# A change to a kernel

A Trainium2 kernel in raw Bass. Each change is traced through the code before it is run; then its result is given, and at the end why.

## The inputs

From the reference program:

~~~python
D_MODEL = 2048
BATCH = 1
SEQ = 256
DEPTH = 2
CHUNK = 64
GDN_HEADS = 8
GDN_HEAD_DIM = 128
GDN_WIDTH = GDN_HEADS * GDN_HEAD_DIM
GDN_CONV = 4
CONV_WIDTH = 1024
CONV_KERNEL = 31
ATT_HEADS = 8
ATT_KV_HEADS = 2
ATT_HEAD_DIM = 128
ATT_WIDTH = ATT_HEADS * ATT_HEAD_DIM
ATT_KV_WIDTH = ATT_KV_HEADS * ATT_HEAD_DIM
IDX_HEADS = 8
IDX_HEAD_DIM = 64
TOPK_MAX = 256
QBLOCK = 128
REL_BUCKETS = 32
REL_MAX_DIST = 128
N_BRANCH = 3
EPS = 1e-6
IN_SPLITS = (3 * GDN_WIDTH, GDN_WIDTH, GDN_HEADS, GDN_HEADS, 2 * CONV_WIDTH, CONV_WIDTH,
             ATT_WIDTH, ATT_KV_WIDTH, ATT_KV_WIDTH, ATT_WIDTH, IDX_HEADS * IDX_HEAD_DIM,
             IDX_HEAD_DIM, IDX_HEADS, N_BRANCH * D_MODEL)
N_IN = sum(IN_SPLITS)
kernel_name = 'hybrid_gdn_conformer_dsa_trunk'
_drawn_inputs = setup_inputs
def setup_inputs(seed: int = 0) -> dict:
    key = jax.random.key(seed)
    ks = jax.random.split(key, 24)
    d = D_MODEL
    def nrm(k, shape, scale):
        return jax.random.normal(k, shape, jnp.float32) * scale
    return {
        'x': nrm(ks[0], (BATCH, SEQ, d), 1.0),
        'c': nrm(ks[1], (BATCH, d), 1.0),
        'rel_bias': nrm(ks[2], (REL_BUCKETS, ATT_HEADS), 0.5),
        'w_ada': nrm(ks[3], (DEPTH, d, 3 * d), 0.5 * d ** -0.5),
        'b_ada': nrm(ks[4], (DEPTH, 3 * d), 0.02),
        'norm_g': 1.0 + nrm(ks[5], (DEPTH, d), 0.02),
        'w_in': nrm(ks[6], (DEPTH, d, N_IN), d ** -0.5),
        'b_gate': nrm(ks[7], (DEPTH, N_BRANCH * d), 0.02),
        'conv_a_w': nrm(ks[8], (DEPTH, GDN_CONV, 3 * GDN_WIDTH), GDN_CONV ** -0.5),
        'a_log': jnp.log(jax.random.uniform(ks[9], (DEPTH, GDN_HEADS), jnp.float32, 1.0, 16.0)),
        'dt_bias': -4.0 + nrm(ks[10], (DEPTH, GDN_HEADS), 0.5),
        'gdn_norm_g': 1.0 + nrm(ks[11], (DEPTH, GDN_HEAD_DIM), 0.02),
        'w_proj_a': nrm(ks[12], (DEPTH, GDN_WIDTH, d), GDN_WIDTH ** -0.5),
        'conv_b_w': nrm(ks[13], (DEPTH, CONV_KERNEL, CONV_WIDTH), CONV_KERNEL ** -0.5),
        'conv_b_b': nrm(ks[14], (DEPTH, CONV_WIDTH), 0.02),
        'ln_b_g': 1.0 + nrm(ks[15], (DEPTH, CONV_WIDTH), 0.02),
        'ln_b_b': nrm(ks[16], (DEPTH, CONV_WIDTH), 0.02),
        'w_proj_b': nrm(ks[17], (DEPTH, CONV_WIDTH, d), CONV_WIDTH ** -0.5),
        'q_norm_g': 1.0 + nrm(ks[18], (DEPTH, ATT_HEAD_DIM), 0.02),
        'k_norm_g': 1.0 + nrm(ks[19], (DEPTH, ATT_HEAD_DIM), 0.02),
        'w_proj_c': nrm(ks[20], (DEPTH, ATT_WIDTH, d), ATT_WIDTH ** -0.5),
        'w_out': nrm(ks[21], (DEPTH, d, d), d ** -0.5),
    }
def setup_inputs(seed=0):
    import zlib
    import numpy as np
    out = dict(_drawn_inputs(seed))
    spreads = {}
    factors = {'rel_bias': 4.21,
     'b_ada': 3.475,
     'norm_g': 7.317,
     'b_gate': 8.0,
     'gdn_norm_g': 8.0,
     'conv_b_b': 8.0,
     'ln_b_g': 8.0,
     'ln_b_b': 8.0,
     'q_norm_g': 8.0,
     'k_norm_g': 8.0}
    for name, (base, spread) in spreads.items():
        noise = np.random.default_rng([zlib.crc32(name.encode()), seed]).standard_normal(out[name].shape)
        drawn = base * np.exp(spread * noise) if base else spread * noise
        out[name] = jnp.asarray(drawn.astype(out[name].dtype))
    for name, factor in factors.items():
        out[name] = (out[name] * factor).astype(out[name].dtype)
    return out
~~~

## The kernel

This version passes the check below. Parts that the changes do not touch are left out, as marked.

~~~python
from contextlib import ExitStack
import math
import numpy as np
import concourse.bass as bass
from concourse import mybir
F32 = mybir.dt.float32
F32R = mybir.dt.float32r
ALU = mybir.AluOpType
ACT = mybir.ActivationFunctionType
AX = mybir.AxisListType
P = 128
D = 2048
T = 256
# ... lines 14 to 21 left out
CW = 1024
CT = CW // P
# ... lines 24 to 47 left out
G_PR = CT // HK
# ... lines 49 to 52 left out
for _n, _s in (("norm_g", KT), ("b_ada", 3 * KT), ("conv_a", 24 * TAPS_A),
               ("conv_b", CT * TAPS_B), ("conv_bb", CT), ("ln_g", CT), ("ln_b", CT), ("gdn_g", 1), ("q_g", 1),
# ... lines 55 to 60 left out
for _n, _s in (("ident", P), ("ones", P), ("tri", P), ("blk", P), ("unit", CHUNK), ("above", CHUNK),
# ... lines 62 to 65 left out
def constants():
# ... lines 67 to 74 left out
    put("ones", np.ones((P, P), np.float32))
# ... lines 76 to 101 left out
def trunk(nc, xt, cvec, rel_bias, w_ada, w_in, w_pa, w_pb, w_pc, w_out, b_gate, params, consts, hot, out):
    ctx = ExitStack()
    with ctx:
        base = 16512
        def sb(name, kb, shape, dt=F32, off=0):
            return nc.alloc_sbuf_tensor_at(name, [P] + list(shape), dt, offset=base + int(kb * 1024) + off)
# ... lines 108 to 131 left out
        gt2 = tiny("gt2", [TT, HEADS])
        ea = tiny("ea", [HEADS])
        gc = tiny("gc", [2, TT, HEADS])
        beg = tiny("beg", [TT, HEADS])
        kde = tiny("kde", [TT, HEADS])
        elast = tiny("elast", [HEADS, NCH])
        top8 = tiny("top8", [8])
        mx = tiny("mx", [HEADS])
        ssum = tiny("ssum", [HEADS])
        rbt = tiny("rbt", [HEADS])
        epsb = tiny("epsb", [3])
        rq = tiny("rq", [HEADS * TT])
        gbias = sb("gbias", 92, [GW])
        gate = sb("gate", 94, [TT, GW])
        merged = sb("merged", 98, [KT, T])
        mtok = sb("mtok", 98, [TT, D])
        yh = sb("yh", 114, [CT, T], F32R)
        yl = sb("yl", 122, [CT, T], F32R)
        qkv = sb("qkv", 130, [24, T])
        qg, kdec, uu = qkv[:, 0:8, :], qkv[:, 8:16, :], qkv[:, 16:24, :]
        aT = sb("aT", 154, [HEADS, TT, CHUNK])
        wT = sb("wT", 162, [HEADS, TT, P])
        pad = TAPS_B - 1
        upad = sb("upad", 170, [CT, pad + T])
        ub = sb("ub", 179, [CT, T])
        qk = sb("qk", 98, [10, T])
        ki = sb("ki", 108, [T])
        vt = sb("vt", 109, [TT, T])
        score = sb("score", 111, [T])
        madd = sb("madd", 113, [T])
        qi = sb("qi", 114, [4, T])
        bias = sb("bias", 118, [3 * HEADS * P])
        sqk = sb("sqk", 146, [10, T])
        probs = sb("probs", 154, [HEADS, T])
        rl = sb("rl", 162, [HEADS, T])
        pt = sb("pt", 162, [TT, HEADS, P])
        oc = sb("oc", 170, [CT, T])
        mraw = sb("mraw", 187, [KT, MISC])
        mh = sb("mh", 187, [KT, MISC], F32R, KT * MISC * 4)
        ml = sb("ml", 187, [KT, MISC], F32R, 2 * KT * MISC * 4)
        mrow = sb("mrow", 205, [T])
        glt = sb("glt", 162, [4, T])
        cacc = sb("cacc", 192, [4, T])
        ctan = sb("ctan", 196, [4, T])
        zs = [sb("zs0", 187, [CT, T]), sb("zs1", 195, [CT, T])]
        zt = sb("zt", 203, [4, T])
        zsc = sb("zsc", 98, [CT, T])
        ztc = sb("ztc", 114, [4, T])
        nsq = [sb("nsq0", 195, [4, T]), sb("nsq1", 199, [4, T])]
        kn = sb("kn", 187, [2, T])
        vs = sb("vs", 191, [2, T])
        vb = sb("vb", 193, [2, TT, P])
        kbg = sb("kbg", 195, [2, TT, P])
        nn = sb("nn", 197, [4, CHUNK])
        tm = sb("tm", 199, [4, CHUNK])
        um = sb("um", 201, [4, CHUNK])
        xm = sb("xm", 205, [4, CHUNK])
        ns = sb("ns", 205, [4, CHUNK])
        gb = sb("gb", 205, [4, P])
        dd = sb("dd", 199, [4, CHUNK])
        egr = sb("egr", 203, [4, P])
        state = sb("state", 187, [HEADS, P])
        vnew = [sb("vnew0", 191, [HEADS, P]), sb("vnew1", 94, [HEADS, P])]
        osq = sb("osq", 138, [CT, T])
# ... lines 196 to 201 stand in the diff
        acc = sb("acc", 170, [2, D])
        rst = sb("rst", 146, [T])
        hotsb = sb("hotsb", 114, [2 * T])
        rbb = sb("rbb", 116, [4, P])
        stage = sb("stage", 118, [STAGES, 2 * T])
        ps = nc.alloc_psum_tensor("ps", [P, 8, 512], F32)
        pb = [ps[:, 4 + n, :] for n in range(4)]
        rstp = ps[:, 5, T:2 * T]
        skew = nc.dram_tensor("skew", (HEADS, P, 2 * T), F32, kind="Internal").ap()
        x1 = nc.dram_tensor("x1", (P, KT * T), F32, kind="Internal").ap()
        sems = {}
        def sem(name):
            if name not in sems:
                sems[name] = ctx.enter_context(nc.semaphore(name))
            return sems[name]
        def c_(name, at=0, n=None):
            o, s = CON[name]
            return con[:, o + at:o + at + (n or s)]
        ident, ones = c_("ident"), c_("ones")
        def p_(layer, name, at=0, n=None):
            o, s = PAR[name]
            return par[:, layer, o + at:o + at + (n or s)]
        def spread(ap, at, shape):
            return ap.unsqueeze(at).broadcast_to(shape)
        raw_landed = [sem(f"raw_landed{n}") for n in range(RING)]
        gemm_free = [sem("gemm_free0"), sem("gemm_free1")]
        ada_landed = [sem(f"ada_landed{n}") for n in range(4)]
        mod_landed = [sem(f"mod_landed{n}") for n in range(2)]
        wi = w_in.rearrange("l (k p) n -> l p k n", p=P)
        wa = w_ada.rearrange("l (k p) n -> l p k n", p=P)
        wo = w_out.rearrange("l (k p) n -> l p k n", p=P)
        wp = {"a": w_pa.rearrange("l (k p) n -> l p k n", p=P), "b": w_pb.rearrange("l (k p) n -> l p k n", p=P),
              "c": w_pc.rearrange("l (k p) n -> l p k n", p=P)}
        GATE = {"a": 0, "b": 1, "c": 2}
        SHIFT, SCALE, GATING = 0, 1, 2
        def merged_ps(q):
            return ps[:, MERGED_B[q]:MERGED_B[q] + 2, :].rearrange("p b (c t) -> p (b c) t", t=T)
        TURN = G_IN + G_PR
        UNIT_A, UNIT_W = 4, 3
        ADA_SIDE = 2
        NORM = (2, 0, 1, 3)
        SCALE_SIDE = UNIT_A + 3 * UNIT_W - 1
        SCALE_AT = {(0, 1): (4, 5), (1, 0): (6, 7), (1, 1): (8, 9), (2, 0): (10, 11), (2, 1): (12, 13),
                    (3, 0): (14,), (3, 1): (15,)}
        def mod_units(layer):
            first = layer * 3 * KT
            return first, first + KT, first + 2 * KT
        def turn_units(layer, br, last):
            if br == "b":
                part = (layer, GATING, UNIT_A) if not last else (layer + 1, SHIFT, 0)
            elif br == "a":
                part = (layer + 1, SHIFT, UNIT_A) if not last else (layer + 1, SCALE, 0)
            return part if br != "c" and part[0] < DEPTH else None
        CONV_EARLY, CONV_MISC = 23, 16
        MOD_T, MERGED_T = 14, 4
        MERGED_B = (0, 4, 6, 2)
        PREP_K, PREP_QK, INV_T0 = 2, 6, 8
        INV_X = [10, 13, 16, 19, 22]
        INV_Y = [11, 14, 17, 20, 23]
        HALF = CHUNK // 2
        CHUNKS = (slice(0, CHUNK), slice(CHUNK, 2 * CHUNK))
        def halves(ap, level, upper):
            w = 1 << level
            if len(ap.shape) == 2:
# ... lines 266 to 426 left out
        def _(act):
# ... lines 428 to 447 left out
            def bias_row(h):
                A.activation(rbb[0:BUCKETS, h % 4], ones[0:BUCKETS, :], ACT.Copy, scale=rbt[0:BUCKETS, h:h + 1]
# ... lines 450 to 468 left out
            for layer in range(DEPTH):
# ... lines 470 to 674 left out
                act.wait_ge(sem("ln_var"), L1)
# ... lines 676 to 692 left out
                tanh_half(lnt[:], ub[:]).then_inc(sem("yb_tanh"), 1)
# ... lines 694 to 698 left out
                A.copy(yh[:], ub[:]).then_inc(sem("yh_ready"), 1)
# ... lines 700 to 745 left out
        def _(pe):
            M = nc.tensor
            def three(o, ls, rs, last, start):
                (lh, ll), (rh, rr) = ls, rs
                M.matmul(o, lh, rh, start=start, stop=False, skip_group_check=True)
                M.matmul(o, lh, rr, start=False, stop=False, skip_group_check=True)
                return M.matmul(o, ll, rh, start=False, stop=last, skip_group_check=True)
# ... lines 753 to 798 left out
            def sum_squares(layer, q, half=None):
                pe.wait_ge(sem("sq_ready"), 4 * layer + q + 1 + (half or 0))
                for kt in range(4 * q + 2 * (half or 0), 4 * q + (4 if half is None else 2 * half + 2)):
                    mm = M.matmul(pb[1][:, 0:T], ones, merged[:, kt], start=kt == 0, stop=kt == KT - 1)
# ... lines 803 to 805 left out
            for h in range(HEADS):
# ... lines 807 to 809 left out
                M.matmul(ps[:, h % 4, :], rbb[0:BUCKETS, h % 4], hotsb[0:BUCKETS, :], start=True, stop=True
# ... lines 811 to 813 left out
            def ada_sum(q):
                pe.wait_ge(sem("ada_summed"), q + 1)
                for part in (SHIFT, SCALE):
                    for j in range(4 * q, 4 * q + 4):
                        mm = M.matmul(pb[2][:, part * KT + j:part * KT + j + 1], acc[:, part, j * P:(j + 1) * P],
                                      ones[:, 0:1], start=True, stop=True)
                mm.then_inc(sem("ada_turned"), 1)
            def mod_sum(part, half):
                for j in range(KT):
                    mm = M.matmul(pb[0][:, part * KT + j:part * KT + j + 1], acc[:, half, j * P:(j + 1) * P],
                                  ones[:, 0:1], start=True, stop=True)
# ... lines 825 to 827 left out
            for layer in range(DEPTH):
# ... lines 829 to 865 left out
                def turn_misc():
                    pe.wait_ge(sem("mrow_ready"), L1)
                    for tt in range(TT):
                        mm = M.transpose(pb[1][:, tt * MISC:(tt + 1) * MISC], mrow[0:MISC, tt * P:(tt + 1) * P],
                                         c_("ident", 0, MISC)[0:MISC, :])
                    mm.then_inc(sem("misc_turned"), 1)
                def qk_sums():
                    pe.wait_ge(sem("sqk_ready"), L1)
                    for h in range(HEADS):
                        for tt in range(TT):
                            M.matmul(pb[2][:, h * TT + tt:h * TT + tt + 1], sqk[:, h, tt * P:(tt + 1) * P],
                                     ones[:, 0:1], start=True, stop=True)
                    M.matmul(pb[3], ones, sqk[:, 8:10].rearrange("p c t -> p (c t)"), start=True, stop=True
                             ).then_inc(sem("qk_ss"), 1)
                qk_sums()
                def index_scores(qb):
# ... lines 882 to 889 left out
                    for h in range(IH):
                        r = slice(64 * (h % 2), 64 * (h % 2) + 64)
                        o = pb[2 * (h % 2) + h // 4][:, (h // 2 % 2) * T:(h // 2 % 2) * T + keys]
                        mm = M.matmul(o, qi[r, h // 2, qb * P:(qb + 1) * P], ki[r, 0:keys], start=True, stop=True)
                    mm.then_inc(sem("idx_done"), 1)
                def logits(qb):
# ... lines 896 to 898 left out
                    if qb == 0:
                        pe.wait_ge(sem("g_ready"), L1)
                        for n, m in enumerate(("tri", "blk")):
                            M.matmul(pb[0][:, P + n * 16:P + n * 16 + 16], c_(m),
                                     gdec[:].rearrange("p a h -> p (a h)"), start=True, stop=True)
                    for h in range(HEADS):
                        o = pb[h // 2][:, (h % 2) * T:(h % 2) * T + keys]
                        mm = M.matmul(o, qk[:, h, qb * P:(qb + 1) * P], qk[:, 8 + h // 4, 0:keys], start=True,
                                      stop=True)
                    mm.then_inc(sem("logits_done"), 1)
                def turn_probs(qb):
# ... lines 910 to 912 left out
                    for kt in range(qb + 1):
                        for h in range(HEADS):
                            mm = M.transpose(ps[:, 4 + 2 * kt + h // 4, (h % 4) * P:(h % 4 + 1) * P],
                                             probs[:, h, kt * P:(kt + 1) * P], ident)
                    mm.then_inc(sem("pt_done"), 1)
                def values(qb):
                    pe.wait_ge(sem("pt_ready"), 2 * layer + qb + 1)
                    for kv in range(KVH):
                        for kt in range(qb + 1):
                            mm = M.matmul(ps[:, 4 + kv, :], vt[:, kt, kv * P:(kv + 1) * P],
# ... lines 923 to 926 left out
                def norm_sums(n):
# ... lines 928 to 930 left out
                    for b in range(2):
                        mm = M.matmul(pb[2 + b], ones, nsq[n % 2][:, 2 * b:2 * b + 2].rearrange("p c t -> p (c t)"),
# ... lines 933 to 941 left out
                with pe.Fori(0, 4) as i:
# ... lines 943 to 955 left out
                    def prep_k():
                        pe.wait_ge(sem("prep_in"), n1)
                        block4(pb[0], lambda o, a, t, m: M.matmul(o, gb[:, m], c_("tri"), start=True, stop=True)
                               ).then_inc(sem("prep_rows"), 1)
                        pe.wait_ge(sem("nrs_ready"), 4 * L1)
                        pe.wait_ge(sem("prep_wT"), n1)
                        block4(pb[3], lambda o, a, t, m: M.transpose(o, vs[:, a, t], ident))
                        block4(pb[2], lambda o, a, t, m: M.transpose(o, kn[:, a, t], ident)
                               ).then_inc(sem("prep_kv"), 1)
                        by_chunk(lambda a, m, r, tr: M.matmul(pb[1][r, m * CHUNK:(m + 1) * CHUNK], kn[:, a, tr],
                                                              kn[:, a, tr], start=True, stop=True))
                    def prep_qk():
                        pe.wait_ge(sem("prep_kvs"), n1)
                        block4(pb[2], lambda o, a, t, m: M.matmul(
                            o, kn[:, a, t], qkv[:, bass.ds(i * 2 + a, 1), t].rearrange("p a t -> p (a t)"),
                            start=True, stop=True)).then_inc(sem("prep_s"), 1)
                    def inv_first():
                        pe.wait_ge(sem("inv_n"), n1)
                        pe.sem_inc(sem("inv_turns"), 1)
                        for m in range(4):
                            for r in CHUNKS:
                                mm = M.matmul(pb[3][r, m * CHUNK:(m + 1) * CHUNK], ns[r, m], c_("unit")[r], start=True,
                                              stop=True)
                        mm.then_inc(sem("inv_t0"), 1)
                    def inv_x(lv):
                        pe.wait_ge(sem("inv_u"), n1 * 6 + (lv - 5))
                        pe.sem_inc(sem("inv_turns"), 1)
                        for m in range(4):
                            for r in CHUNKS:
                                mm = M.matmul(pb[0][r, m * CHUNK:(m + 1) * CHUNK], nn[r, m], um[r, m], start=True,
                                              stop=True)
                        mm.then_inc(sem("inv_x"), 1)
                    def inv_y(lv):
                        pe.wait_ge(sem("inv_xs"), n1 * 5 + (lv - 4))
                        pe.wait_ge(sem("inv_t"), n1 * 5 + (lv - 4))
                        pe.sem_inc(sem("inv_turns"), 1)
                        for m in range(4):
                            for r in CHUNKS:
                                mm = M.matmul(pb[3][r, m * HALF:(m + 1) * HALF], tm[r, m], halves(xm[r, m], lv + 1, 1),
                                              start=True, stop=True)
                        mm.then_inc(sem("inv_yu"), 1)
                        if lv < 4:
                            for m in range(4):
                                for r in CHUNKS:
                                    mm = M.matmul(pb[1][r, m * HALF:(m + 1) * HALF], xm[r, m],
                                                  halves(tm[r, m], lv + 1, 0), start=True, stop=True)
                            mm.then_inc(sem("inv_yt"), 1)
                    def prep_uw():
                        pe.wait_ge(sem("inv_u"), n1 * 6)
                        pe.sem_inc(sem("inv_turns"), 1)
                        for m in range(4):
                            for r in CHUNKS:
                                M.matmul(pb[1][r, m * P:(m + 1) * P], um[r, m], vb[r, m // 2, m % 2], start=True,
                                         stop=True)
                        for m in range(4):
                            for c, r in enumerate(CHUNKS):
                                mm = M.matmul(pb[2 + c][:, m * CHUNK:(m + 1) * CHUNK], kbg[r, m // 2, m % 2], um[r, m],
                                              start=True, stop=True)
                        mm.then_inc(sem("prep_uw"), 1)
                    plan = {PREP_K: [prep_k], PREP_QK: [prep_qk], INV_T0: [inv_first]}
                    for lv in range(5):
                        plan.setdefault(INV_X[lv], []).append(lambda lv=lv: inv_x(lv))
                        plan.setdefault(INV_Y[lv], []).append(lambda lv=lv: inv_y(lv))
                    gemm(i * TURN + hc, i + gn[0], 0, H, before=plan, tok=True)
                    pe.wait_ge(sem("y_split"), 3 * layer + 1)
                    gemm(i * TURN + (hc + G_IN), i + gn[1], 1, Y, G_PR, tok=True,
                         before={kt - KT: steps for kt, steps in plan.items() if kt >= KT})
                    prep_uw()
                hc += 4 * TURN
                gn = [gn[0] + 4, gn[1] + 4]
# ... lines 1026 to 1039 stand in the diff
                    for h in range(HEADS):
                        mm = M.matmul(ps[:, 4 + h // 4, (h % 4) * P:(h % 4 + 1) * P], wT[:, h, tt],
                                      state[:, h], start=True, stop=True)
                    mm.then_inc(sem("scan_w"), 1)
                def scan_o(c):
                    tt = c // 2
                    if c == 0:
                        pe.wait_ge(sem("prep_wT"), 4 * L1 + 1)
                    else:
                        pe.wait_ge(sem("scan_os"), 4 * layer + c)
                    pe.wait_ge(sem("scan_v"), 4 * layer + c + 1)
                    for h in range(HEADS):
                        o = pb[2][:, h * CHUNK:(h + 1) * CHUNK]
                        if c > 0:
                            M.matmul(o, state[:, h], qg[:, h, c * CHUNK:(c + 1) * CHUNK], start=True, stop=False)
                        mm = M.matmul(o, vnew[c % 2][:, h], aT[:, h, tt], start=c == 0, stop=True)
                    mm.then_inc(sem("scan_o"), 1)
                    if c < NCH - 1:
                        for h in range(HEADS):
                            mm = M.matmul(ps[:, 4 + h // 4, (h % 4) * P:(h % 4 + 1) * P],
                                          kdec[:, h, tt * P:(tt + 1) * P], vnew[c % 2][:, h], start=True, stop=True)
                        mm.then_inc(sem("scan_k"), 1)
                def o_sums():
                    pe.wait_ge(sem("o_sq"), L1)
                    for b in range(4):
                        mm = M.matmul(pb[b], ones, osq[:, 2 * b:2 * b + 2].rearrange("p c t -> p (c t)"),
                                      start=True, stop=True)
                    mm.then_inc(sem("o_ss"), 1)
                group(0, H, before={1: [ln_sum], 2: [lambda: scan_o(0)], 6: [lambda: scan_w(1)],
                                    9: [lambda: scan_o(1)], 13: [lambda: scan_w(2)]})
                group(1, H, before={0: [lambda: scan_o(2)], 2: [ln_var], 4: [lambda: scan_w(3)],
                                    7: [lambda: scan_o(3)]})
                group(0, H, before={2: [o_sums]})
                group(1, H)
                passes = mod_units(layer)
                def gate_turns(branch, first, n, before=None, before_proj=None):
                    at = hc + first * TURN
                    with pe.Fori(0, n) as i:
                        gemm(i * TURN + at, i + (gn[0] + first), 0, H, tok=True, before=before)
                        pe.wait_ge(sem("y_split"), 3 * layer + branch)
                        gemm(i * TURN + (at + G_IN), i + (gn[1] + first), 1, Y, G_PR, tok=True, before=before_proj)
                def gating_sum():
                    pe.wait_ge(sem("mod_used"), 2 + passes[0] + KT)
                    mod_sum(GATING, 0)
                def shift_sum():
                    pe.wait_ge(sem("mod_used"), 2 + passes[1] + KT)
                    mod_sum(SHIFT, 1)
                gate_turns(2, 0, 3)
                gate_turns(2, 3, 1)
                gating_sum()
                hc += 4 * TURN
                gn = [gn[0] + 4, gn[1] + 4]
                def turn_merged(q):
                    if q == 0:
                        pe.wait_ge(gemm_free[0], gn[0] + 5)
                    if q == 1 and layer < DEPTH - 1:
                        pe.wait_ge(sem("shift_taken"), 1)
                    pe.wait_ge(sem("merge_done"), 12 * layer + 9 + q)
                    for ct in range(4):
                        for tt in range(TT):
                            at = (ct % 2) * T + tt * P
                            mm = M.transpose(ps[:, MERGED_B[q] + ct // 2, at:at + P],
                                             mtok[:, tt, q * GW + ct * P:q * GW + (ct + 1) * P], ident)
                    mm.then_inc(sem("merged_turned"), 1)
                gate_turns(3, 0, 3)
# ... lines 1105 to 1128 left out
        def _(dve):
# ... lines 1130 to 1143 left out
            V.scalar_tensor_tensor(cond[:], cond[:], 1.0, craw[:], ALU.add, ALU.mult)
# ... lines 1145 to 1153 left out
            def ada_part(q, k0, k1):
                wide, side = ps[:, 6:8, :], acc[:, :, q * GW:(q + 1) * GW]
                V.drain()
                for kt in range(k0, k1):
# ... lines 1158 to 1165 left out
                    else:
                        u = V.scalar_tensor_tensor(o, w, cond[:, kt:kt + 1], wide if kt > ahead else side,
                                                   ALU.mult, ALU.add)
# ... lines 1169 to 1173 left out
            def mod_unit(kt, u, s, which, last=KT - 1, first=UNIT_A):
# ... lines 1175 to 1182 left out
                else:
                    unit = V.scalar_tensor_tensor(o, w, cond[:, kt:kt + 1], wide if first < kt <= last else side,
                                                  ALU.mult, ALU.add)
                unit.then_inc(sem("mod_used"), 1)
            def mods_from(layer, part):
                dst = gout[:] if part == GATING else mods[:, part * KT:(part + 1) * KT]
                return V.tensor_tensor(dst, pb[0][:, part * KT:(part + 1) * KT],
                                       p_(layer, "b_ada", part * KT, KT), ALU.add)
            def layer_mods(layer):
# ... lines 1192 to 1194 left out
                V.scalar_tensor_tensor(gsc[:], mods[:, KT:2 * KT], 1.0, p_(layer, "norm_g"), ALU.add, ALU.mult)
# ... lines 1196 to 1199 left out
            def quarter_mods(q):
                part = slice(4 * q, 4 * q + 4)
                dve.wait_ge(sem("ada_turned"), q + 1)
                for n in (SHIFT, SCALE):
                    at = n * KT + 4 * q
                    last = V.tensor_tensor(mods[:, at:at + 4], pb[2][:, at:at + 4], p_(0, "b_ada", at, 4), ALU.add)
# ... lines 1206 to 1208 left out
                V.scalar_tensor_tensor(gsc[:, part], mods[:, KT + 4 * q:KT + 4 * q + 4], 1.0,
                                       p_(0, "norm_g", 4 * q, 4), ALU.add, ALU.mult)
                V.drain()
            for layer in range(DEPTH):
# ... lines 1213 to 1221 left out
                def shifted_low(q):
                    dve.wait_ge(sem("hh_ready"), 4 * layer + q + 1)
                    for kt in range(4 * q, 4 * q + 4):
                        m = V.scalar_tensor_tensor(al[:, kt], merged[:, kt], mods[:, kt:kt + 1],
                                                   ah[:, kt].bitcast(F32), ALU.add, ALU.subtract)
                    m.then_inc(sem("hT_ready"), 1)
                for q in range(4):
                    if layer == 0:
# ... lines 1230 to 1240 left out
                        for kt in range(4 * q, 4 * q + 4):
                            m = V.tensor_scalar(merged[:, kt], merged[:, kt], gsc[:, kt:kt + 1], mods[:, kt:kt + 1],
                                                ALU.mult, ALU.add)
# ... lines 1244 to 1258 left out
                def glu(i):
                    dve.wait_ge(sem("glt_ready"), 2 * layer + i + 1)
                    pair = 3 if layer == 0 and i else 1
                    u = V.scalar_tensor_tensor(upad[:, 4 * i:4 * i + 4, pad:], pairv(pair), 1.0, glt[:], ALU.add,
# ... lines 1263 to 1266 left out
                def conv_b(half, n0, n1):
                    for n in range(n0, n1):
                        for ct in range(4 * half, 4 * half + 4):
# ... lines 1270 to 1274 left out
                            else:
                                V.scalar_tensor_tensor(o, upad[:, ct, back:back + T], w, o, ALU.mult, ALU.add)
                        V.drain()
                def conv_b_out(half):
                    for ct in range(4 * half, 4 * half + 4):
                        V.tensor_scalar(ub[:, ct], ps[:, 4 + ct // 2, (ct % 2) * T:(ct % 2 + 1) * T], 0.5,
                                        p_(layer, "conv_bb", ct, 1), ALU.mult, ALU.add)
# ... lines 1282 to 1299 left out
                V.tensor_tensor(gt1[:], tok[:, :, 2 * HEADS:], spread(p_(layer, "dt"), 1, [P, TT, HEADS]), ALU.add)
# ... lines 1301 to 1313 left out
                V.tensor_scalar(beta[:], gt2[:], 0.5, 0.5, ALU.mult, ALU.add)
                V.tensor_scalar(hbeta[:], gt2[:], 0.25, 0.25, ALU.mult, ALU.add)
                dve.wait_ge(sem("soft_out"), L1)
                V.tensor_tensor(gdec[:], gdec[:], gt1[:], ALU.add)
# ... lines 1318 to 1320 left out
                def choose(qb, between=None):
# ... lines 1322 to 1325 left out
                    for h in range(1, IH):
                        V.drain()
                        V.scalar_tensor_tensor(sc, rl[:, h, 0:keys], tok[:, qb, h:h + 1], sc, ALU.mult, ALU.add)
# ... lines 1329 to 1340 left out
                def soft_max(qb):
# ... lines 1342 to 1346 left out
                    for h in range(HEADS):
                        V.scalar_tensor_tensor(probs[:, h, 0:keys],
                                               pb[h // 2][:, (h % 2) * T:(h % 2) * T + keys],
                                               rq[:, h * TT + qb:h * TT + qb + 1], bs[:, h], ALU.mult, ALU.add)
                    V.drain()
                    pr = probs[:, :, 0:keys]
                    V.tensor_tensor(pr, pr, spread(madd[:, 0:keys], 1, [P, HEADS, keys]), ALU.add)
                    V.drain()
                    V.tensor_reduce(mx[:], pr, AX.X, ALU.max)
# ... lines 1356 to 1369 left out
                def conv_a(i):
                    dve.wait_ge(sem("w_used"), hc + (i + 1) * G_IN)
                    wide = pairv(i % 2)
                    for back in range(TAPS_A):
                        for ct in range(4):
# ... lines 1375 to 1377 left out
                            else:
                                last = V.scalar_tensor_tensor(cacc[:, ct, back:], wide[:, ct, 0:T - back], w,
                                                              cacc[:, ct, back:], ALU.mult, ALU.add)
# ... lines 1381 to 1384 left out
                def silu_a(i):
                    dve.wait_ge(sem("conv_a_tanh"), 6 * layer + i + 1)
                    V.scalar_tensor_tensor(qkv[:, 4 * i:4 * i + 4], ctan[:], 1.0, cacc[:], ALU.add, ALU.mult)
# ... lines 1388 to 1407 left out
                def z_silu(n, half, zbuf):
                    dve.wait_ge(sem("zt_ready"), 6 * layer + n + 1)
                    tanh = ztc if n < 2 else zt
                    V.scalar_tensor_tensor(zbuf[:, 4 * half:4 * half + 4], tanh[:], 1.0, pairv(half), ALU.add,
                                           ALU.mult).then_inc(gemm_free[half], 1)
                    done("zt_free")
                def gate_add(i, at, n):
                    dve.wait_ge(sem("gbias_landed"), (i + (n + 1)) * 16)
                    dve.wait_ge(sem("w_used"), i * TURN + (at + G_IN))
                    V.tensor_tensor(ps[:, 0:2, :], ps[:, 0:2, :], spread(gbias[:], 1, [P, TT, GW]), ALU.add
                                    ).then_inc(sem("gate_sum"), 1)
                    done("gbias_free")
                def merge(i, at, n, first):
# ... lines 1421 to 1424 left out
                    if first:
                        V.scalar_tensor_tensor(dst, gate[:], 1.0, o, ALU.add, ALU.mult).then_inc(gemm_free[1], 1)
                    else:
                        V.scalar_tensor_tensor(o, gate[:], 1.0, o, ALU.add, ALU.mult)
                        V.drain()
                        V.tensor_tensor(dst, dst, o, ALU.add).then_inc(gemm_free[1], 1)
# ... lines 1431 to 1437 left out
                def prep_turn(i, between=None):
# ... lines 1439 to 1446 left out
                    dve.wait_ge(sem("prep_rows"), n1)
                    for r in CHUNKS:
                        V.tensor_tensor(dd[r].rearrange("p (a c) t -> p a c t", a=2), bank(0)[r, :, :, r],
                                        scal(gc[:, 0], CHUNK, r), ALU.subtract)
                    V.drain()
                    V.tensor_tensor(nn[:], dd[:], spread(c_("above"), 1, [P, 4, CHUNK]), ALU.max)
                    V.tensor_tensor(um[:], dd[:], spread(c_("below"), 1, [P, 4, CHUNK]), ALU.min
                                    ).then_inc(sem("prep_d"), 1)
                    dve.wait_ge(sem("prep_kv"), n1)
                    V.tensor_tensor(vb[:], bank(3), scal(hbeta), ALU.mult)
                    V.tensor_tensor(kbg[:], bank(2), scal(beg), ALU.mult)
                    V.tensor_tensor(kdec[:, bass.ds(i * 2, 2), :].rearrange("p a (c t) -> p a c t", c=TT), bank(2),
                                    scal(kde), ALU.mult).then_inc(sem("prep_kvs"), 1)
                    dve.wait_ge(sem("prep_exp"), n1)
                    V.tensor_tensor(nn[:].rearrange("p (a c) t -> p a c t", a=2),
                                    nn[:].rearrange("p (a c) t -> p a c t", a=2), scal(beta, CHUNK), ALU.mult)
                    V.drain()
                    dve.wait_ge(sem("prep_s"), n1)
                    V.tensor_tensor(nn[:], narrow(1), nn[:], ALU.mult)
                    V.drain()
                    V.tensor_tensor(ns[:], nn[:], spread(c_("level", 0, CHUNK), 1, [P, 4, CHUNK]), ALU.mult
                                    ).then_inc(sem("inv_n"), 1)
                    V.drain()
                    idb = spread(c_("unit"), 1, [P, 4, CHUNK])
                    V.tensor_tensor(tm[:], idb, ns[:], ALU.subtract).then_inc(sem("inv_t"), 1)
                    for r in CHUNKS:
                        V.tensor_tensor(aT[r, bass.ds(i * 2, 2)], bank(2)[r, :, :, r],
                                        um[r].rearrange("p (a c) t -> p a c t", a=2), ALU.mult)
                    V.drain()
                    dve.wait_ge(sem("inv_t0"), n1)
                    V.tensor_tensor(um[:], idb, narrow(3), ALU.subtract
                                    ).then_inc(sem("inv_u"), 1)
                    V.drain()
                    q = qkv[:, bass.ds(i * 2, 2), :]
                    for lv in range(1, 6):
                        dve.wait_ge(sem("inv_x"), n1 * 5 + (lv - 5))
                        V.tensor_tensor(xm[:], narrow(0), spread(c_("level", lv * CHUNK, CHUNK), 1, [P, 4, CHUNK]),
                                        ALU.mult).then_inc(sem("inv_xs"), 1)
                        if lv == 1:
                            V.tensor_copy(elast[:, bass.ds(i * 2, 2), :],
                                          egr[:].rearrange("p (a c) (x t) -> p a (c x) t", a=2, t=CHUNK
                                                           )[:, :, :, CHUNK - 1])
                        if lv <= 2:
                            V.tensor_tensor(q[:, lv - 1], q[:, lv - 1],
                                            egr[:, 2 * lv - 2:2 * lv].rearrange("p c t -> p (c t)"), ALU.mult)
                        dve.wait_ge(sem("inv_yu"), n1 * 5 + (lv - 5))
                        u = halves(um[:], lv, 1)
                        V.tensor_tensor(u, u, pb[3][:, 0:4 * HALF].rearrange("p (m g s) -> p m g s", m=4, s=1 << lv),
                                        ALU.subtract).then_inc(sem("inv_u"), 1)
                        if lv < 5:
                            dve.wait_ge(sem("inv_yt"), n1 * 4 + (lv - 4))
                            t = halves(tm[:], lv, 0)
                            V.tensor_tensor(t, t, pb[1][:, 0:4 * HALF].rearrange("p (m g s) -> p m g s", m=4, s=1 << lv),
                                            ALU.subtract).then_inc(sem("inv_t"), 1)
                        if between and lv <= 2:
                            between(lv - 1)
                        if lv == 3:
                            gate_add(i, hc, 12 * layer)
                    merge(i, hc, 12 * layer, True)
                    dve.wait_ge(sem("prep_uw"), n1)
                    V.tensor_copy(uu[:, bass.ds(i * 2, 2), :].rearrange("p a (c t) -> p a c t", c=TT), bank(1))
                def split_yc(half):
                    dve.wait_ge(sem("yh_ready"), 3 * layer + 1)
                    part = slice(4 * half, 4 * half + 4)
# ... lines 1511 to 1516 stand in the diff
                        dve.wait_ge(sem("nrs_ready"), 4 * layer + m + 1)
                        V.scalar_tensor_tensor(qkv[:, part], qkv[:, part], P ** -0.5 if NORM[m] < 2 else 1.0,
                                               nsq[m % 2][:], ALU.mult, ALU.mult).then_inc(sem("normed"), 1)
                z_silu(0, 0, zsc)
                norm_qk(0, 1)
                V.drain()
                prep_inputs(0)
                dve.wait_ge(sem("oc_ready"), 2 * L1)
                V.scalar_tensor_tensor(oc[:, 0:4], oc[:, 0:4], 0.5, zsc[:, 0:4], ALU.mult, ALU.mult)
                norm_qk(2, 3)
                V.drain()
                z_silu(1, 1, zsc)
                hc += 2 * G_IN
# ... lines 1530 to 1536 stand in the diff
                def scan_v(c):
                    tt, r = c // 2, slice(CHUNK * (c % 2), CHUNK * (c % 2) + CHUNK)
                    u = uu[r, :, tt * P:(tt + 1) * P]
                    if c == 0:
                        V.tensor_copy(vnew[0][r], u).then_inc(sem("scan_v"), 1)
                    else:
                        dve.wait_ge(sem("scan_w"), 3 * layer + c)
                        V.tensor_tensor(vnew[c % 2][r], u, ps[r, 4:6, :].rearrange("p b (c t) -> p (b c) t", t=P),
                                        ALU.subtract).then_inc(sem("scan_v"), 1)
                def scan_s(c):
                    dve.wait_ge(sem("scan_k"), 3 * layer + c + 1)
                    for h in range(HEADS):
                        dk = ps[:, 4 + h // 4, (h % 4) * P:(h % 4 + 1) * P]
                        if c == 0:
                            last = V.tensor_copy(state[:, h], dk)
                        else:
                            last = V.scalar_tensor_tensor(state[:, h], state[:, h], elast[:, h, c:c + 1], dk,
                                                          ALU.mult, ALU.add)
                    last.then_inc(sem("scan_s"), 1)
                    V.drain()
                V.memset(vnew[0][CHUNK:P], 0.0)
                V.drain()
                scan_v(0)
                V.memset(vnew[1][0:CHUNK], 0.0)
                dve.wait_ge(sem("ln_sum"), L1)
                V.tensor_scalar(lst[:, 0], pb[3][:, 0:T], 1.0 / CW, None, ALU.mult)
                V.drain()
                V.tensor_tensor(ub[:, 0:4], ub[:, 0:4], spread(lst[:, 0], 1, [P, 4, T]), ALU.subtract)
                scan_s(0)
                V.tensor_tensor(ub[:, 4:8], ub[:, 4:8], spread(lst[:, 0], 1, [P, 4, T]), ALU.subtract)
# ... lines 1567 to 1574 stand in the diff
                dve.wait_ge(sem("ln_rms"), L1)
                V.reciprocal(lst[:, 1], lst[:, 1])
                V.drain()
                for ct in range(CT):
                    V.scalar_tensor_tensor(ub[:, ct], ub[:, ct], p_(layer, "ln_g", ct, 1), lst[:, 1], ALU.mult,
                                           ALU.mult)
                V.drain()
                for ct in range(CT):
                    V.tensor_scalar(ub[:, ct], ub[:, ct], p_(layer, "ln_b", ct, 1), None, ALU.add)
                done("ln_out")
                z_silu(3, 1, zs[1])
                def gating_units(*n):
                    for m in n:
                        mod_unit(m, passes[0] + m, m % 2, 0, first=0)
                dve.wait_ge(sem("o_rms"), L1)
                V.scalar_tensor_tensor(qg, qg, p_(layer, "gdn_g"), ors[:], ALU.mult, ALU.mult)
                z_silu(4, 0, zs[0])
                dve.wait_ge(sem("yb_tanh"), L1)
                V.scalar_tensor_tensor(ub[:], lnt[:], 1.0, ub[:], ALU.add, ALU.mult)
                V.drain()
                V.scalar_tensor_tensor(ub[:], ub[:], 0.25, zs[1][:], ALU.mult, ALU.mult).then_inc(sem("yb_ready"), 1)
                gating_units(0, 1)
                dve.wait_ge(sem("yh_ready"), 3 * layer + 2)
                V.tensor_tensor(yl[:], ub[:], yh[:].bitcast(F32), ALU.subtract).then_inc(sem("y_split"), 1)
                gating_units(2, 3)
                z_silu(5, 1, zs[0])
                hc += 4 * G_IN
                V.scalar_tensor_tensor(qg, qg, 0.5, zs[0][:], ALU.mult, ALU.mult).then_inc(sem("ya_ready"), 1)
                def turn(i, br, n0, last_a=False):
                    plan = turn_units(layer, br, i == 3)
                    if plan:
                        l, part, kt = plan
                        at = passes[(part + 1) % 3] + kt
                        k0 = 0 if i == 3 else i * 4
                    def units(first):
                        for n in range(first, first + 2):
                            if plan:
                                mod_unit(k0 + (kt + n), k0 + (at + n), n % 2, 0 if part == GATING else 1 - part,
                                         first=0 if part == GATING else UNIT_A)
                    units(0)
                    if last_a and layer < DEPTH - 1:
                        dve.wait_ge(sem("mod_summed"), 3 * layer + 2)
                        mods_from(layer + 1, SHIFT).then_inc(sem("shift_taken"), 1)
                    gate_add(i, hc, n0)
                    if last_a:
                        return units
                    units(2)
                for i in range(4):
                    turn(i, "b", 12 * layer + 4)
                    merge(i, hc, 12 * layer + 4, False)
                hc += 4 * TURN
                dve.wait_ge(sem("yh_ready"), 3 * layer + 3)
                V.tensor_tensor(yl[:], qg, yh[:].bitcast(F32), ALU.subtract).then_inc(sem("y_split"), 1)
                dve.wait_ge(sem("mod_summed"), 3 * layer + 1)
                mods_from(layer, GATING)
                V.drain()
                V.tensor_scalar(gout[:], gout[:], 0.5, None, ALU.mult)
                last_layer = layer == DEPTH - 1
                for i in range(3):
                    turn(i, "a", 12 * layer + 8)
                    merge(i, hc, 12 * layer + 8, False)
                units = turn(3, "a", 12 * layer + 8, True)
                def merged_low(q):
                    dve.wait_ge(sem("mgh_ready"), 4 * layer + q + 1)
                    V.tensor_tensor(al[:, 4 * q:4 * q + 4], merged_ps(q),
# ... lines 1640 to 1648 left out
                for j in range(4):
# ... lines 1650 to 1654 left out
                    for ct in range(4):
                        n = 4 * j + ct
                        o = ps[:, 2 * (j % 2) + ct // 2, (ct % 2) * T:(ct % 2 + 1) * T]
                        last = V.scalar_tensor_tensor(xs[:, n], o, gout[:, n:n + 1], xs[:, n], ALU.mult, ALU.add)
# ... lines 1659 to 1666 left out
def kernel(x, c, rel_bias, w_ada, b_ada, norm_g, w_in, b_gate, conv_a_w, a_log, dt_bias, gdn_norm_g, w_proj_a,
# ... lines 1668 to 1680 left out
    packed = {"norm_g": by_channel(norm_g, KT), "b_ada": by_channel(b_ada, 3 * KT),
              "conv_a": taps(conv_a_w, 24), "conv_b": taps(conv_b_w, CT),
              "conv_bb": by_channel(conv_b_b, CT), "ln_g": by_channel(ln_b_g, CT), "ln_b": by_channel(ln_b_b, CT),
# ... lines 1684 to 1700 left out
~~~

## The check

Each version is built for the chip and then run in the instruction-level simulator with its race detector on. The run must end, and the outputs must be finite and agree with the reference within bounds. A version can fail by a data race, a semaphore race, a deadlock, NaN or inf, wrong values, a read of memory that it has not written, or a refusal by the build. The simulator fills memory that was never written with NaN and refuses most reads of bytes that still belong to an earlier tile.

## Change 1, to the kernel above

~~~diff
--- before.py
+++ after.py
@@ -196,6 +196,7 @@
         ors = sb("ors", 154, [CT, T])
         lst = sb("lst", 170, [2, T])
         lnt = sb("lnt", 122, [CT, T])
+        lss = sb("lss", 172, [2, T])
         xs = sb("xs", 130, [KT, T])
         adaw = [sb(f"adaw{n}", at, [2, 2, GW]) for n, at in enumerate((154, 162, 187, 195))]
         modw = [sb("modw0", 146, [D]), sb("modw1", 162, [D])]
@@ -1026,14 +1027,11 @@
                 def ln_sum():
                     pe.wait_ge(sem("inv_u"), 6 * 4 * L1)
                     pe.wait_ge(sem("prep_wT"), 4 * L1 + 1)
-                    for kt in range(CT):
-                        mm = M.matmul(pb[3][:, 0:T], ones, ub[:, kt], start=kt == 0, stop=kt == CT - 1)
-                    mm.then_inc(sem("ln_sum"), 1)
+                    pe.wait_ge(sem("ln_tiles"), L1)
+                    M.matmul(pb[3][:, 0:T], ones, lss[:, 0], start=True, stop=True).then_inc(sem("ln_sum"), 1)
                 def ln_var():
                     pe.wait_ge(sem("ln_sq"), L1)
-                    for kt in range(CT):
-                        mm = M.matmul(pb[3][:, T:2 * T], ones, lnt[:, kt], start=kt == 0, stop=kt == CT - 1)
-                    mm.then_inc(sem("ln_var"), 1)
+                    M.matmul(pb[3][:, T:2 * T], ones, lss[:, 1], start=True, stop=True).then_inc(sem("ln_var"), 1)
                 def scan_w(c):
                     tt = c // 2
                     pe.wait_ge(sem("scan_s"), 3 * layer + c)
@@ -1511,6 +1509,10 @@
                     s = V.tensor_tensor(yl[:, part], oc[:, part], yh[:, part].bitcast(F32), ALU.subtract)
                     if half:
                         s.then_inc(sem("y_split"), 1)
+                def ln_tiles(n):
+                    if n == 0:
+                        V.tensor_reduce(lss[:, 0], ub[:].rearrange("p c t -> p t c"), AX.X, ALU.add
+                                        ).then_inc(sem("ln_tiles"), 1)
                 def norm_qk(*ms):
                     for m in ms:
                         part = slice(4 * NORM[m], 4 * NORM[m] + 4)
@@ -1530,7 +1532,7 @@
                 V.scalar_tensor_tensor(oc[:, 4:8], oc[:, 4:8], 0.5, zsc[:, 4:8], ALU.mult, ALU.mult)
                 done("yc_ready")
                 for i in range(4):
-                    prep_turn(i, split_yc if i == 0 else None)
+                    prep_turn(i, split_yc if i == 0 else ln_tiles if i == 2 else None)
                     if i < 3:
                         prep_inputs(i + 1)
                 hc += 4 * TURN
@@ -1567,8 +1569,11 @@
                 scan_v(1)
                 V.tensor_tensor(lnt[:, 0:4], ub[:, 0:4], ub[:, 0:4], ALU.mult)
                 scan_s(1)
-                V.tensor_tensor(lnt[:, 4:8], ub[:, 4:8], ub[:, 4:8], ALU.mult).then_inc(sem("ln_sq"), 1)
+                V.tensor_tensor(lnt[:, 4:8], ub[:, 4:8], ub[:, 4:8], ALU.mult)
                 scan_v(2)
+                V.drain()
+                V.tensor_reduce(lss[:, 1], lnt[:].rearrange("p c t -> p t c"), AX.X, ALU.add
+                                ).then_inc(sem("ln_sq"), 1)
                 z_silu(2, 0, zs[1])
                 scan_s(2)
                 scan_v(3)
~~~

### Trace

1. The diff, hunk by hunk.
 - Hunk 1 adds `lss = sb("lss", 172, [2, T])`, an alias in SBUF with 2 x 256 x 4 = 2048 bytes per partition, at 172 to 174 KiB.
 - Hunk 2 changes TensorE's `ln_sum` and `ln_var`. Each 8-matmul group becomes one matmul of `lss[:, 0]` or `lss[:, 1]` into `pb[3]` (bank 7), and `ln_sum` gains a wait on the new semaphore `ln_tiles`.
 - Hunk 3 adds the Vector function `ln_tiles(n)`, which reduces `ub` into `lss[:, 0]`.
 - Hunk 4 passes `ln_tiles` as `between` for `i == 2`.
 - Hunk 5 moves the `ln_sq` increment from the second square to a new reduce of `lnt` into `lss[:, 1]`, placed after `scan_v(2)` and a drain.

2. Which tiles share 172 to 174 KiB?
 - `oc` is 8 x 256 x 4 = 8 KiB, at 170 to 178.
 - `upad` is 8 x 286 x 4 = 9152 bytes, from 170 to just under 179.
 - `acc` is 2 x 2048 x 4 = 16 KiB, at 170 to 186, so `lss` lies inside `acc[:, 0]`.
 - `lst` is 2 KiB at 170 to 172 and ends where `lss` starts.
 - `wT`, `rl`, `pt`, `modw1` and the second `adaw` are each 8 KiB from 162 and end at 170.
 - `ub` starts at 179 and `ors` ends at 162.
 The live neighbours to test are therefore `oc`, `upad` and `acc`. The allocations of lines 108 to 131 are left out and are not judged.

3. Is `oc` dead when `lss[:, 0]` is written? Vector's last uses are in `split_yc(0)` and `split_yc(1)`: `V.tensor_tensor(yl[:, part], oc[:, part], yh[:, part].bitcast(F32), ALU.subtract)`. These run as `between` in `prep_turn(0, ...)`. Each comes after `dve.wait_ge(sem("yh_ready"), 3 * layer + 1)`, which follows ScalarE's production of `yh`. The new write comes two turns later, in `prep_turn(2)`, after several `V.drain()` calls and waits on TensorE. The write-after-read on `oc` is closed on Vector by those drains, and on ScalarE by `yh_ready`. The ScalarE line that copies `oc` is left out, but its count is the one waited on.

4. Is `upad` dead? Its bytes were already overwritten by `oc`, so the convolution had finished before step 3's point.

5. Is `ub` complete at turn 2? `conv_b_out` writes `ub[:, ct]` from `ps[:, 4 + ct // 2, ...]`, banks 4 to 7, which `conv_b` fills using `upad`. `upad` is gone before `oc` exists, and prep uses banks 4 to 7 itself. Both halves precede the prep loop on Vector. No printed write to `ub` falls between them and the centring after `ln_sum`. The reduce therefore sees the same data that the removed matmuls read.

6. How often does `ln_tiles` fire? `if between and lv <= 2: between(lv - 1)` gives n = 0 at lv 1 and n = 1 at lv 2. The body runs only for `n == 0`, and only turn 2 receives the function. The conditional `split_yc if i == 0 else ln_tiles if i == 2 else None` gives turns 0, 1, 2, 3 the values split_yc, None, ln_tiles, None. The total is 1 after layer 0 and 2 after layer 1. TensorE waits for `L1`, used here as layer + 1, so 1 then 2. One incrementer and exact counts leave no semaphore race.

7. Shapes of the reduce. `ub[:].rearrange("p c t -> p t c")` is [128, 256, 8], and `AX.X` removes the innermost 8, leaving [128, 256] = `lss[:, 0]`. Dim 0 stays the partition dim. Input and output are F32 in SBUF, and free-dim reduction is what the Trainium skill's VectorE page allows. The stride of 256 elements costs speed only. Summing 8 tiles and then the 128 partitions by `ones` gives the same total over 1024 channels, so `1.0 / CW` still fits.

8. Could the new wait in `ln_sum` deadlock? It runs at kt 1 of the first `group(0, H)`, after the four-turn `Fori`. The same function already waits for `inv_u` at 24 * L1, which Vector reaches only in turn 3. Turn 2's reduce is earlier in Vector's program, and the reduce waits for nothing of its own. The cycle question closes.

9. Does TensorE read finished bytes? The increment is attached to the reduce itself, so it fires on completion, and the wait precedes the matmul. `lss[:, 0]` is not written again before `ln_sum` has been waited on by Vector.

10. Second reduce, ordering on Vector. The sequence is: square 0:4, `scan_s(1)` (ends in `V.drain()`), square 4:8, `scan_v(2)`, `V.drain()`, reduce of all of `lnt`. The skill's VectorE page warns that the automatic pipeline flush does not make a same-engine read-after-write safe. Here an explicit drain stands between the last square and the reduce. The centred `ub` feeding the squares is unchanged, and `scan_v(1)` sits before square 0:4.

11. Does delaying `ln_sq` close a loop?
 - TensorE order is `scan_w(2)` at kt 13 of group 0, `scan_o(2)` at kt 0 of group 1, `ln_var` at kt 2, then `scan_w(3)`.
 - Vector order is `scan_v(2)` (needs `scan_w` at 3 * layer + 2), reduce with `ln_sq`, `z_silu(2)`, `scan_s(2)`.
 - `scan_w(2)` needs `scan_s` at 3 * layer + 2, raised by `scan_s(1)`, which stands before the reduce.
 - `scan_o(2)` needs `scan_v(2)`, also before the reduce.
 - The reduce needs nothing from `ln_var`, and Vector first waits for the variance chain at `ln_rms`, later on.
 No cycle appears.

12. Bank 7. `ln_sum` writes columns 0:T with `start=True, stop=True`; Vector reads them after `ln_sum`. `ln_var` writes columns T:2T of the same bank, and its `start=True` clears the whole bank's written bits. Does that harm an open group? `ln_sum`'s matmul is complete and nothing accumulates in bank 7. The scan's accumulating pairs are in `pb[2]`, bank 6. Vector's read of columns 0:T precedes the squares and `ln_sq`, so it cannot collide with `ln_var`. ScalarE reads after `ln_var`.

13. `acc` against `lss`. The gating units write `acc[:, 0]` after `dve.wait_ge(sem("ln_rms"), L1)`. ScalarE reaches that increment through `act.wait_ge(sem("ln_var"), L1)`, and so after TensorE has read `lss[:, 1]`. In the other direction, the `acc` sums left by layer 0 have been overwritten by `upad` and `oc` before layer 1's turn 2.

14. `lnt` was formerly read by TensorE and is now read by Vector. Its next writer is ScalarE's `tanh_half(lnt[:], ub[:])`. Vector's `done("ln_out")` comes after the reduce, `ln_var` and `ln_rms`, and ScalarE itself waits `ln_var`, which follows the reduce's completion. The overwrite is ordered.

15. Weighing. No wait lost its incrementer: `ln_sum`, `ln_sq` and `ln_var` still rise once a layer. One more semaphore joins the pool. The riskiest access is the write of `lss[:, 0]` over `oc` in turn 2, closed by `split_yc` in turn 0 with its `yh_ready` wait; next is the reduce of `lnt`, closed by the added `V.drain()`. The remaining doubt is confined to left-out allocations and waits. The forecast is that the version passes.

Verdict before the run: it passes the check (chance of passing: 90 in 100).

### Result

The version passed the check. It also gave the right result on a Trainium2 chip.

## Why change 1 passed

A near version failed with a data race:

~~~text
RaceCondition: Single-core race (core 0)
READ(lnt_133) without proper synchronization with prior op WRITE(lnt_133) which is DVE instruction #746, but this READ is only synchronized with DVE instructions through #745.
Prior Instruction I-18188 : DVE TensorTensor out=[dt.float32@lnt_133_set+1024:[[2048, 128], [1, 1024]]] in=[dt.float32@ub_88_set+1024:[[2048, 128], [1, 1024]], dt.float32@ub_88_set+1024:[[2048, 128], [1, 1024]]] op=AluOpType.mult 
Current Instruction I-18191 : DVE TensorReduce out=[dt.float32@lss_134_set+256:[[512, 128], [1, 256]]] in=[dt.float32@lnt_133_set:[[2048, 128], [1, 256], [256, 8]]] op=AluOpType.add axis=AxisListType.X  update:S[ln_sq]++1
~~~

From that version to this one:

~~~diff
--- before.py
+++ after.py
@@ -1572,4 +1572,5 @@
                 V.tensor_tensor(lnt[:, 4:8], ub[:, 4:8], ub[:, 4:8], ALU.mult)
                 scan_v(2)
+                V.drain()
                 V.tensor_reduce(lss[:, 1], lnt[:].rearrange("p c t -> p t c"), AX.X, ALU.add
                                 ).then_inc(sem("ln_sq"), 1)
~~~

The tightest point is the new reduce into `lss[:, 1]`. It reads all of `lnt`, whose upper half is written by `V.tensor_tensor(lnt[:, 4:8], ub[:, 4:8], ub[:, 4:8], ALU.mult)` two Vector operations earlier. Only `scan_v(2)` lies between, and its wait on `scan_w` orders Vector after TensorE work that does not depend on this square. The added `V.drain()` orders the square before the reduce.

The near version lacks exactly that line. Its message names the write of `lnt` at element offset 1024, which is `lnt[:, 4:8]`, as DVE #746 (I-18188), and the reduce into `lss` at offset 256 (I-18191), synchronised only through #745. The lower half is not the reported pair: `scan_s(1)` ends in `V.drain()` after its write.

The deciding rule is the checker's, seen in the message: Vector program order alone does not order a read after a write. The Trainium skill's VectorE page agrees that the automatic flush does not make a same-engine read-after-write safe, and says that AWS's compiler treats one as needing a semaphore. It also reports that one intervening operation removed the stale read in its measured cases, and no chip run of the near version is shown, so whether it would do harm there is left open.

Before the change TensorE was the reader of `lnt` for the sum, protected by `pe.wait_ge(sem("ln_sq"), L1)`. The other new read, of `ub`, follows earlier prep-turn drains.

The trace in hindsight. The forecast was right. Step 10 decided it: it listed the square of `lnt[:, 4:8]`, `scan_v(2)`, `V.drain()` and the reduce, and named the explicit drain as the closing line. The near version's message confirms that exact pair. The recount agrees: `lss` takes 2048 bytes, `upad` 9152, `ln_tiles` fires once per layer, and `inv_u` reaches 24 after four turns of 6. Step 3 leaned on a left-out ScalarE line for `oc`, and step 2 left the allocations of the omitted lines unjudged; the pass shows no conflict reported there by the checker, and the chip run gave the right result.

To carry over. When a reduction moves from TensorE to the Vector engine that produced its input, check each half of that input for a drain or semaphore between its last Vector write and the new read; the semaphore that guarded the old reader does not guard the new one.
